# A change to a kernel

A Trainium2 kernel in Tile. Each change is traced through the code before it is run; then its result is given, and at the end why.

## The inputs

From the reference program:

~~~python
D_MODEL = 1024
BATCH = 1
SEQ = 2048
DEPTH = 2
GRID_W = 64
CTX_LEN = 256
EPS = 1e-6
N_DIR = 2
CONV_K = 3
SSD_HEADS = 6
SSD_HEAD_DIM = 64
SSD_GROUPS = 2
SSD_HPG = SSD_HEADS // SSD_GROUPS
SSD_STATE = 64
SSD_CHUNK = 128
SSD_WIDTH = SSD_HEADS * SSD_HEAD_DIM
GDN_HEADS = 4
GDN_HEAD_DIM = 64
GDN_CHUNK = 64
GDN_WIDTH = GDN_HEADS * GDN_HEAD_DIM
ATTN_Q_HEADS = 6
ATTN_KV_HEADS = 2
ATTN_GROUP = ATTN_Q_HEADS // ATTN_KV_HEADS
ATTN_HEAD_DIM = 64
ATTN_WIDTH = ATTN_Q_HEADS * ATTN_HEAD_DIM
ATTN_KV_WIDTH = ATTN_KV_HEADS * ATTN_HEAD_DIM
ATTN_BLOCK = 128
ROPE_THETA = 10000.0
D_MIX = SSD_WIDTH + GDN_WIDTH + ATTN_WIDTH
CONV_SPLITS = (SSD_WIDTH, SSD_GROUPS * SSD_STATE, SSD_GROUPS * SSD_STATE, GDN_WIDTH, GDN_WIDTH, GDN_WIDTH)
CONV_DIM = sum(CONV_SPLITS)
PROJ_SPLITS = (CONV_DIM, SSD_WIDTH, N_DIR * SSD_HEADS, GDN_WIDTH, N_DIR * GDN_HEADS, N_DIR * GDN_HEADS,
               ATTN_WIDTH, ATTN_KV_WIDTH, ATTN_KV_WIDTH, ATTN_WIDTH)
def setup_inputs(seed: int = 0) -> dict:
    key = jax.random.key(seed)
    ks = jax.random.split(key, 24)
    f32 = jnp.float32
    def nrm(k, shape, s):
        return jax.random.normal(k, shape, f32) * s
    def dt_bias_init(k, shape):
        dt = jnp.exp(jax.random.uniform(k, shape, f32, math.log(1e-3), math.log(1e-1)))
        return dt + jnp.log(-jnp.expm1(-dt))
    return {
        'x': nrm(ks[0], (BATCH, SEQ, D_MODEL), 1.0),
        'c': nrm(ks[1], (BATCH, D_MODEL), 1.0),
        'ctx': nrm(ks[2], (BATCH, CTX_LEN, D_MODEL), 1.0),
        'c_ctx': nrm(ks[3], (D_MODEL,), 1.0),
        'norm_w': 1.0 + nrm(ks[4], (DEPTH, D_MODEL), 0.02),
        'w_mod': nrm(ks[5], (DEPTH, D_MODEL, 3 * D_MODEL), D_MODEL ** -0.5),
        'b_mod': nrm(ks[6], (DEPTH, 3 * D_MODEL), 0.01),
        'w_in': nrm(ks[7], (DEPTH, D_MODEL, PROJ_DIM), D_MODEL ** -0.5),
        'conv_w': nrm(ks[8], (DEPTH, CONV_K, CONV_DIM), CONV_K ** -0.5),
        'conv_b': nrm(ks[9], (DEPTH, CONV_DIM), 0.01),
        'ssd_A_log': jnp.log(jax.random.uniform(ks[10], (DEPTH, N_DIR, SSD_HEADS), f32, 1.0, 16.0)),
        'ssd_dt_bias': dt_bias_init(ks[11], (DEPTH, N_DIR, SSD_HEADS)),
        'ssd_D': 1.0 + nrm(ks[12], (DEPTH, SSD_HEADS), 0.1),
        'ssd_norm_w': 1.0 + nrm(ks[13], (DEPTH, SSD_WIDTH), 0.02),
        'gdn_A_log': jnp.log(jax.random.uniform(ks[14], (DEPTH, N_DIR, GDN_HEADS), f32, 1.0, 16.0)),
        'gdn_dt_bias': dt_bias_init(ks[15], (DEPTH, N_DIR, GDN_HEADS)),
        'gdn_norm_w': 1.0 + nrm(ks[16], (DEPTH, GDN_HEAD_DIM), 0.02),
        'q_norm_w': 1.0 + nrm(ks[17], (DEPTH, ATTN_HEAD_DIM), 0.02),
        'k_norm_w': 1.0 + nrm(ks[18], (DEPTH, ATTN_HEAD_DIM), 0.02),
        'w_out': nrm(ks[19], (DEPTH, D_MIX, D_MODEL), D_MIX ** -0.5),
    }
def setup_inputs(seed=0):
    import zlib
    import numpy as np
    out = dict(_drawn_inputs(seed))
    spreads = {}
    factors = {'ctx': 3.143,
     'norm_w': 3.513,
     'b_mod': 3.564,
     'conv_b': 8.0,
     'ssd_D': 22.448,
     'ssd_norm_w': 14.906,
     'gdn_norm_w': 8.0,
     'q_norm_w': 8.0,
     'k_norm_w': 8.0}
    for name, (base, spread) in spreads.items():
        noise = np.random.default_rng([zlib.crc32(name.encode()), seed]).standard_normal(out[name].shape)
        drawn = base * np.exp(spread * noise) if base else spread * noise
        out[name] = jnp.asarray(drawn.astype(out[name].dtype))
    for name, factor in factors.items():
        out[name] = (out[name] * factor).astype(out[name].dtype)
    return out
~~~

## The kernel

This version passes the check below. Parts that the changes do not touch are left out, as marked.

~~~python
from contextlib import ExitStack
import numpy as np
import concourse.bass as bass
import concourse.tile as tile
from concourse import mybir
from concourse._compat import with_exitstack
F32 = mybir.dt.float32
F32R = mybir.dt.float32r
AF = mybir.ActivationFunctionType
ALU = mybir.AluOpType
AX = mybir.AxisListType
PSUM = bass.MemoryType.PSUM
DRAM = bass.MemoryType.DRAM
P = 128
D = 1024
KD = D // P
LC, LX = 256, 2048
NTOK = LC + LX
NT = NTOK // P
TC = LC // P
DEPTH = 2
EPS = 1e-6
CONV = 1408
NM = CONV // P
PROJ = 3100
NAT0 = CONV
QKV0 = 2076
AZ0 = 2716
# ... lines 29 to 34 stand in the diff
    k = np.arange(P)
    kk, ii = k[:, None], k[None, :]
    same = (kk // 64) == (ii // 64)
    loc = np.arange(64)[None, :]
    kl = kk % 64
    parts = dict(
        ident=np.eye(P),
        suf=kk > ii, sub=kk < ii, lef=kk <= ii, geb=kk >= ii,
        guf=(kk > ii) & same, gub=(kk < ii) & same, glef=(kk <= ii) & same, ggeb=(kk >= ii) & same,
        cle=kl <= loc, cge=kl >= loc, clt=kl < loc, cgt=kl > loc,
        ones=np.ones((P, P)),
        par=(kk // 64) == np.arange(2)[None, :],
        two=(kk % 2) == np.arange(2)[None, :],
    )
    off, arrs, o = {}, [], 0
    for n, a in parts.items():
# ... lines 51 to 53 left out
        arrs.append(a)
# ... lines 55 to 68 left out
def hybrid_kernel(ctx, tc, x, c, ctx_in, c_ctx, norm_w, w_mod, b_mod, w_in, conv_w, conv_b, ssd_A_log,
# ... lines 70 to 72 left out
    const = ctx.enter_context(tc.tile_pool(reuse_waits="tile", name="const", bufs=1))
    lay = ctx.enter_context(tc.tile_pool(reuse_waits="tile", name="lay", bufs=2))
    dram = ctx.enter_context(tc.tile_pool(name="dram", bufs=1, space=DRAM))
# ... lines 76 to 79 left out
    def cc(n):
        o, w = C_OFF[n]
        return cst[:, o:o + w]
    ident = cc("ident")
# ... lines 84 to 90 left out
    with tc.tile_pool(reuse_waits="tile", name="ini", bufs=1) as ini:
        th = ini.tile([P, 2, KD], F32, name="th")
        nc.scalar.activation(out=th, in_=cl, func=AF.Tanh, scale=0.5)
        nc.vector.scalar_tensor_tensor(out=th, in0=th, scalar=1.0, in1=cl, op0=ALU.add, op1=ALU.mult)
        nc.vector.tensor_scalar(out=th, in0=th, scalar1=0.5, scalar2=None, op0=ALU.mult)
        nc.vector.tensor_copy(sch[:, :, 0:2].rearrange("p k j -> p j k"), th)
        nc.vector.tensor_tensor(out=sch[:, :, 2:4].rearrange("p k j -> p j k"), in0=th,
                                in1=sch[:, :, 0:2].bitcast(F32).rearrange("p k j -> p j k"), op=ALU.subtract)
# ... lines 99 to 102 left out
    qt_d = dram.tile([P, HQ, NTOK], F32, name="qt_d")
# ... lines 104 to 111 left out
    sr_d = dram.tile([HQ * NTOK], F32, name="sr_d")
    sm_d = dram.tile([HQ * NTOK], F32, name="sm_d")
    xn_d = dram.tile([NT, P, 384], F32, name="xn_d")
    mx_d = dram.tile([D, NTOK], F32, name="mx_d")
# ... lines 116 to 121 left out
    def constants():
        nc.sync.dma_start(cst, cst_in)
        nc.gpsimd.tensor_copy(identr, ident)
        for n in maskr:
            nc.gpsimd.tensor_copy(maskr[n], cc(n))
# ... lines 127 to 132 left out
    def layer_vectors(l, L, ps=None):
        lv = L[0]
        with ExitStack() as vx:
            vp = vx.enter_context(tc.tile_pool(reuse_waits="tile", name="vec", bufs=1))
            if ps is None:
                pool = vx.enter_context(tc.tile_pool(reuse_waits="tile", name="vps0", bufs=1, space=PSUM, side="right"))
# ... lines 139 to 147 left out
            pt = ps("ptv")
            nc.tensor.transpose(pt[:, 0:80], rows, ident[:80, :80])
            nc.vector.tensor_copy(lv, pt[:, 0:80])
            nc.vector.tensor_scalar(out=lv[:, 32:76], in0=lv[:, 32:76], scalar1=0.5, scalar2=None, op0=ALU.mult)
            nc.vector.tensor_scalar(out=lv[:, 79:80], in0=lv[:, 79:80], scalar1=0.5, scalar2=None, op0=ALU.mult)
    def layer_rows(l, L):
# ... lines 154 to 159 left out
        for a, src in enumerate((q_norm_w, k_norm_w)):
            nc.sync.dma_start(qkw[:, a, :], src[l:l + 1, :].to_broadcast([P, 64]))
    def modulation(l, L, ps=None, parts=(0, 1), hook=None, wmp=None):
# ... lines 163 to 165 left out
        early = ps is None
        with ExitStack() as vx:
            if ps is None:
                pool = vx.enter_context(tc.tile_pool(reuse_waits="tile", name="vps1", bufs=1, space=PSUM, side="right"))
                ps = lambda name: pool.tile([P, 512], F32, name=name, bufs=2 if name == "pmv" else 1)
            if early:
                wmp = vx.enter_context(tc.tile_pool(reuse_waits="tile", name="wm", bufs=6, side="right"))
            for nb in (0, 2, 1, 3, 4, 5):
                if (0 if nb < 4 else 1) not in parts:
                    continue
                ns = slice(nb * 512, nb * 512 + 512)
                pm = ps("pmv")[0:4, :]
                kn = 2
                for kh in range(KD // kn):
                    if hook and nb == 0 and kh == 3:
                        hook()
                    ks = slice(kn * kh, kn * kh + kn)
                    wt = wmp.tile([P, kn, 512], F32, name="wmt")
                    nc.sync.dma_start(wt, wm[:, ks, ns])
                    wh = wmp.tile([P, kn, 512], F32R, name="wmh")
                    nc.scalar.copy(out=wh, in_=wt)
                    wl = wmp.tile([P, kn, 512], F32R, name="wml")
                    eng = nc.gpsimd if kh % 2 == 1 else nc.vector
                    eng.tensor_tensor(out=wl, in0=wt, in1=wh.bitcast(F32), op=ALU.subtract)
                    for k in range(kn):
                        for i, w in enumerate((wh, wl)):
# ... lines 192 to 195 left out
                two = cc("two")[0:4, :]
                if nb < 4:
                    pt = ps("pmt")[:, 0:8]
                    for j in range(4):
                        nc.tensor.matmul(pt[:, 2 * j:2 * j + 2], mr[:, j * P:(j + 1) * P], two, start=True, stop=True)
                    mt = mod[nb % 2][:, 4 * (nb // 2):4 * (nb // 2) + 4, :]
                    nc.vector.tensor_tensor(out=mt, in0=pt.rearrange("p (j c) -> p j c", c=2),
                                            in1=lv[:, 4 * nb:4 * nb + 4, None].to_broadcast([P, 4, 2]), op=ALU.add)
                    if nb >= 2:
                        nc.vector.scalar_tensor_tensor(out=mt, in0=mt, scalar=1.0,
                                                       in1=lv[:, 16 + 4 * nb:20 + 4 * nb, None].to_broadcast([P, 4, 2]), op0=ALU.add, op1=ALU.mult)
                else:
                    pt = ps("pmt")[0:2, :]
# ... lines 209 to 214 left out
    for l in range(DEPTH):
# ... lines 216 to 226 left out
        kv = kvx.enter_context(tc.tile_pool(reuse_waits="tile", name="kv", bufs=1, side="right" if l % 2 else "left"))
        khh = kv.tile([P, HK, NTOK], F32R, name="khh")
        klo = kv.tile([65, HK, NTOK], F32R, name="klo")
        v1 = kv.tile([P, NT, 129], F32, name="v1")
        gates = lay.tile([P, NT, 28], F32, name="gates", bufs=1)
        with ExitStack() as ax:
            xp = ax.enter_context(tc.tile_pool(reuse_waits="tile", name="xp", bufs=2))
            npool = ax.enter_context(tc.tile_pool(reuse_waits="tile", name="np", bufs=2))
            hp = ax.enter_context(tc.tile_pool(reuse_waits="tile", name="hp", bufs=1))
            wtp = ax.enter_context(tc.tile_pool(reuse_waits="tile", name="wtp", bufs=2))
            wp = ax.enter_context(tc.tile_pool(reuse_waits="tile", name="wp", bufs=2))
            cp = ax.enter_context(tc.tile_pool(reuse_waits="tile", name="cp", bufs=2))
            ptr = ax.enter_context(tc.tile_pool(reuse_waits="tile", name="ptr", bufs=3, space=PSUM))
            pmm = ax.enter_context(tc.tile_pool(reuse_waits="tile", name="pmm", bufs=5, space=PSUM))
# ... lines 241 to 248 left out
            def qk_tile(t, ps, h0, nh):
# ... lines 250 to 277 left out
                nq = min(nh, HQ - h0)
                hl = npool.tile([P, 5, 2, 64], F32R, name="hl")
                nc.scalar.copy(out=hl[:, :nq, 0, :], in_=xq[:, :nq, :])
                nc.vector.tensor_tensor(out=hl[:, :nq, 1, :], in0=xq[:, :nq, :], in1=hl[:, :nq, 0, :].bitcast(F32), op=ALU.subtract)
                if nh > nq:
                    nc.scalar.copy(out=hl[:, 1:3, :, :], in_=xq[:, 1:3, None, :].to_broadcast([P, 2, 2, 64]))
                    nc.vector.tensor_tensor(out=hl[:, 3:5, 0, :], in0=xq[:, 1:3, :], in1=hl[:, 1:3, 0, :].bitcast(F32), op=ALU.subtract)
                    nc.vector.tensor_copy(hl[:, 3:5, 1, 0:1], cc("ones")[:, 0:2, None])
                qo = npool.tile([P, 5, P], F32R, name="qo", bufs=1)
                ts = slice(t * P, (t + 1) * P)
                for a, b in ((0, 3), (3, 5)):
                    pt = ptr.tile([P, 4, P], F32R, name="ptq", tag="pt")
                    for i in range(a, b):
                        w = 65 if nh > nq and i >= 3 else P
                        nc.tensor.transpose(pt[0:w, i - a, :], hl[:, i, :, :].rearrange("p a d -> p (a d)")[:, 0:w], identr)
                    pf = pt.bitcast(F32)
                    if nh == nq:
                        nc.scalar.copy(out=qo[:, a:b, :], in_=pf[:, 0:b - a, :])
                    elif a == 0:
                        nc.scalar.copy(out=qo[:, 0:1, :], in_=pf[:, 0:1, :])
                        nc.scalar.copy(out=khh[:, :, ts], in_=pf[:, 1:3, :])
                    else:
                        nc.scalar.copy(out=klo[:, :, ts], in_=pf[0:65, 0:2, :])
                nc.sync.dma_start(qt_d[:, h0:h0 + nq, ts], qo[:, :nq, :].bitcast(F32))
            def prep(t0, tb):
                j = 1 if t0 + tb < TC else 0
                xs = []
                for u in range(2):
# ... lines 306 to 311 left out
                    nc.vector.tensor_scalar(out=ss[:, 0:1], in0=ss[:, 0:1], scalar1=1.0 / D, scalar2=EPS,
                                            op0=ALU.mult, op1=ALU.add)
                    rsqrt(ss[:, 1:2], ss[:, 0:1], 1)
                    nc.vector.tensor_scalar(out=xt, in0=xt, scalar1=ss[:, 1:2], scalar2=None, op0=ALU.mult)
                    xs.append(xt)
                sl = slice(tb * P, tb * P + 256)
                for k2 in range(KD // 2):
                    pt = ptr.tile([P, 2, 256], F32, name="pt")
                    for kq in range(2):
                        k = 2 * k2 + kq
                        for u in range(2):
                            nc.tensor.transpose(pt[:, kq, u * P:(u + 1) * P], xs[u][:, k * P:(k + 1) * P], ident)
                    ht = xp.tile([P, 2, 256], F32, name="ht")
                    for kq in range(2):
                        k = 2 * k2 + kq
                        nc.scalar.activation(out=ht[:, kq, :], in_=pt[:, kq, :], func=AF.Identity,
                                             bias=mod[k // 4][:, k % 4, j:j + 1], scale=mod[k // 4][:, 4 + k % 4, j:j + 1])
                    ks = slice(2 * k2, 2 * k2 + 2)
                    nc.vector.tensor_copy(hi[:, ks, sl], ht)
                    nc.vector.tensor_tensor(out=lo[:, ks, sl], in0=ht, in1=hi[:, ks, sl].bitcast(F32), op=ALU.subtract)
            def load_w(c0, w):
                wh = wp.tile([P, KD, w], F32R, name="wh", tag="wh")
                wl = wp.tile([P, KD, w], F32R, name="wl", tag="wl")
                for kh in range(2):
                    ks = slice(4 * kh, 4 * kh + 4)
                    wt = wtp.tile([P, 4, w], F32, name="wt", tag="wt")
                    nc.sync.dma_start(wt, w_l[:, ks, c0:c0 + w])
                    nc.scalar.copy(out=wh[:, ks, :], in_=wt)
                    nc.vector.tensor_tensor(out=wl[:, ks, :], in0=wt, in1=wh[:, ks, :].bitcast(F32), op=ALU.subtract)
                return wh, wl
            with (tc.high_priority() if l else ExitStack()):
# ... lines 343 to 346 left out
            for g, (t0, ntl) in enumerate(GRP):
                for bi, (kind, c0, w, arg) in enumerate(blocks):
                    if g == 0 and bi == 3:
                        nc.gpsimd.tensor_copy(v1[:, :, 64:65], cc("ones")[:, None, 0:1].to_broadcast([P, NT, 1]))
                    wh, wl = load_w(c0, w) if g or bi else w_first
                    if kind == "n":
                        for u in range(ntl):
# ... lines 354 to 360 left out
                            for k in range(KD):
                                a = slice(u * P, (u + 1) * P)
# ... lines 363 to 365 left out
                            if arg < 2:
                                zw = 334 if arg == 0 else 50
                                zn = cp.tile([P, 334], F32, name="zn", tag="zn")
                                if arg == 0:
                                    nc.scalar.activation(out=zn, in_=ps, func=AF.Tanh, scale=0.5)
                                    nc.vector.scalar_tensor_tensor(out=zn, in0=zn, scalar=1.0, in1=ps, op0=ALU.add, op1=ALU.mult)
                                    nc.sync.dma_start(zn_d[t, :, 0:334], zn)
                                else:
# ... lines 374 to 380 left out
                                    for o0, s0, n0 in ((0, 0, 50), (50, 62, 256)):
                                        nc.scalar.activation(out=zn[:, o0:o0 + n0], in_=ps[:, s0:s0 + n0], func=AF.Tanh, scale=0.5)
                                        nc.vector.scalar_tensor_tensor(out=zn[:, o0:o0 + n0], in0=zn[:, o0:o0 + n0], scalar=1.0,
                                                                       in1=ps[:, s0:s0 + n0], op0=ALU.add, op1=ALU.mult)
                                    nc.sync.dma_start(zn_d[t, :, 334:640], zn[:, 0:306])
                            else:
                                if arg == 2:
                                    qk_tile(t, ps, 0, 5)
                                else:
                                    nc.vector.tensor_copy(v1[:, t, 0:64], ps[:, 192:256])
                                    nc.vector.tensor_copy(v1[:, t, 65:129], ps[:, 256:320])
# ... lines 392 to 394 left out
                    else:
                        for m in range(w // P):
                            ch = c0 // P + m
# ... lines 398 to 408 left out
                            for sb, (s0, sn) in enumerate(((0, 256), (256, 512)) if g == 0 else ((0, 384), (384, 384))):
                                if last and g == 0 and sb == 0 and (kind == "z" or ch in (4, 5, 6)):
# ... lines 411 to 420 left out
                                if kind == "z":
                                    z = cp.tile([P, 512], F32, name="z", tag="z", bufs=1)
                                    nc.scalar.activation(out=z[:, :sn], in_=ps, func=AF.Tanh, scale=0.5)
                                    nc.vector.scalar_tensor_tensor(out=z[:, :sn], in0=z[:, :sn], scalar=1.0, in1=ps,
                                                                   op0=ALU.add, op1=ALU.mult)
                                    nc.sync.dma_start(zt_d[(arg + m) * P:(arg + m + 1) * P,
                                                           t0 * P + s0:t0 * P + s0 + sn], z[:, :sn])
                                else:
                                    d0 = s0 + 2 if g else s0 + 1 + sb
                                    nc.scalar.copy(out=raw[:, d0:d0 + sn], in_=ps)
                            if kind == "t":
                                nc.gpsimd.tensor_copy(halo[:, ch, :], raw[:, 768:770])
                                n0 = GT if g < 2 else GT + 1
                                acc = cp.tile([P, GT + 1], F32, name="acc", tag="acc", bufs=1)
                                th = cp.tile([P, GT + 1], F32, name="th", bufs=1)
                                nc.vector.tensor_scalar(out=acc[:, :n0], in0=raw[:, 1:1 + n0], scalar1=lv[:, 43 + ch:44 + ch],
                                                        scalar2=lv[:, 65 + ch:66 + ch], op0=ALU.mult, op1=ALU.add)
                                nc.vector.scalar_tensor_tensor(out=acc[:, :n0], in0=raw[:, 0:n0], scalar=lv[:, 32 + ch:33 + ch],
                                                               in1=acc[:, :n0], op0=ALU.mult, op1=ALU.add)
                                nc.vector.scalar_tensor_tensor(out=acc[:, :n0], in0=raw[:, 2:2 + n0], scalar=lv[:, 54 + ch:55 + ch],
                                                               in1=acc[:, :n0], op0=ALU.mult, op1=ALU.add)
                                nc.scalar.activation(out=th[:, :n0], in_=acc[:, :n0], func=AF.Tanh)
                                nc.vector.scalar_tensor_tensor(out=th[:, :n0], in0=th[:, :n0], scalar=1.0, in1=acc[:, :n0],
                                                               op0=ALU.add, op1=ALU.mult)
                                r0 = slice(ch * P, (ch + 1) * P)
                                if g == 0:
                                    nc.sync.dma_start(cv_d[r0, 0:256], th[:, 0:256])
                                    nc.sync.dma_start(cv_d[r0, 256:767], th[:, 257:768])
                                else:
                                    b0 = t0 * P - 1
                                    nc.sync.dma_start(cv_d[r0, b0:b0 + n0], th[:, :n0])
# ... lines 452 to 459 stand in the diff
            def banks(nx, n):
                psx.close()
                psg[:] = [nx and psx.enter_context(tc.tile_pool(reuse_waits="tile", name="ps_x", bufs=nx, space=PSUM)),
                          psx.enter_context(tc.tile_pool(reuse_waits="tile", name="ps_g", bufs=n, space=PSUM)), 0]
            def slot(name):
                return psg[1].tile([P, 512], F32, name=name, tag="g")
            def aslot(name):
                psg[2] += 1
                if psg[0] and psg[2] > 60 and psg[2] % 4 == 0:
                    return psg[0].tile([P, 512], F32, name=name, tag="x")
                return ps_s.tile([P, 512], F32, name=name, tag="s")
            banks(1, 3)
            nmz = [ap_.tile([P, 4, 65], F32R, name=f"nmz{i}", bufs=1) for i in range(2)]
            for i in range(2):
                nc.gpsimd.memset(nmz[i].bitcast(F32), 0.0)
            turn = iter(range(1000))
            def unit_max(h, q0, qn, k0t, k1t, st):
                kvh = h // 3
                q2 = ap_.tile([P, 512], F32R, name="q2", bufs=3)
                qm = ap_.tile([65, 512], F32R, name="qm", bufs=3)
                with tc.high_priority():
                    nc.sync.dma_start(q2[:, :qn].bitcast(F32), qt_d[:, h, q0:q0 + qn])
                    nc.sync.dma_start(qm[0:64, :qn].bitcast(F32), qt_d[0:64, h, q0:q0 + qn])
                st.update(q2=q2, qm=qm)
                kn = (k1t - k0t) * P
                pieces = [(a, min(512, kn - a)) for a in range(0, kn, 512)]
                nu = qn // P
                mx = ap_.tile([P, 4, 5], F32, name="mx", bufs=2)
                for u in range(nu):
                    for i, (a, n) in enumerate(pieces):
                        pq = aslot("pq")
                        nc.tensor.matmul(pq[:, :n], q2[:, u * P:(u + 1) * P], khh[:, kvh, k0t * P + a:k0t * P + a + n],
                                         start=True, stop=True)
                        nc.vector.tensor_reduce(mx[:, u, i:i + 1], pq[:, :n], axis=AX.X, op=ALU.max)
                        yield
                nz = nmz[next(turn) % 2]
                nc.vector.tensor_reduce(nz[:, 0:nu, 64:65], mx[:, 0:nu, 0:len(pieces)], axis=AX.X, op=ALU.max, negate=True)
                for _ in range(3):
                    yield
                pm = aslot("pm")
                for u in range(nu):
# ... lines 501 to 533 stand in the diff
                    pv()
                os_ = ap_.tile([65, 512], F32, name="os_", bufs=1)
                nc.scalar.copy(out=os_[:, :qn], in_=po[0:65, :qn])
# ... lines 537 to 542 stand in the diff
            def load_wo():
                wsp = bx.enter_context(tc.tile_pool(reuse_waits="tile", name="wsp", bufs=5, side="right"))
                dpool.append(wsp)
                dw = bx.enter_context(tc.tile_pool(reuse_waits="tile", name="dw", bufs=1, side="right"))
                wo = w_out[l].rearrange("(k p) n -> p k n", p=P)
                raw = []
                for k in range(KD):
                    ws = wsp.tile([P, D], F32, name="ws", tag="ws")
                    nc.sync.dma_start(ws, wo[:, k, :])
                    raw.append(ws)
                    if k >= 5 - 1:
                        split_wo(dw, raw.pop(0))
                    yield
                while raw:
                    split_wo(dw, raw.pop(0))
            def split_wo(dw, ws):
                k = len(woh)
                woh.append(dw.tile([P, D], F32R, name=f"woh{k}"))
                wol.append(dw.tile([P, D], F32R, name=f"wol{k}"))
                nc.scalar.copy(out=woh[k], in_=ws)
                nc.vector.tensor_tensor(out=wol[k], in0=ws, in1=woh[k].bitcast(F32), op=ALU.subtract)
            def sslot(name):
                return ps_s.tile([P, 512], F32, name=name, tag="s")
            def next_layer():
                if not last:
                    Ln.append(layer_tiles())
                    layer_vectors(l + 1, Ln[0], ps=sslot)
                    yield
                    yield from modulation(l + 1, Ln[0], ps=sslot, wmp=wmp)
                    layer_rows(l + 1, Ln[0])
# ... lines 573 to 580 stand in the diff
                    sm = ap_.tile([P, 24], F32, name="sm", bufs=2)
                    fl = slice(HQ * q0, HQ * (q0 + qn))
                    nc.sync.dma_start(sm[:, :w], sm_d[fl].rearrange("(p w) -> p w", w=w))
                    nc.vector.reciprocal(sm[:, :w], sm[:, :w])
                    nc.sync.dma_start(sr_d[fl].rearrange("(p w) -> p w", w=w), sm[:, :w])
                def adv(gs, n):
                    while n and gs:
                        if next(gs[0], gs) is gs:
                            gs.pop(0)
                        else:
                            n -= 1
                side_work = load_wo()
# ... lines 593 to 622 stand in the diff
            gpx = bx.enter_context(ExitStack())
            gp = gpx.enter_context(tc.tile_pool(reuse_waits="tile", name="gp", bufs=1))
            gqx = ExitStack()
            gq = gqx.enter_context(tc.tile_pool(reuse_waits="tile", name="gq", bufs=1))
            ot0 = TC if last else 0
            sp = gq.tile([P, NT, 20], F32, name="sp")
            al = gq.tile([P, NT, 20], F32, name="al")
            alh = gq.tile([P, NT, 20], F32R, name="alh")
            all_ = gq.tile([P, NT, 20], F32R, name="all_")
            be = gq.tile([P, NT, 8], F32, name="be")
            ecum = gq.tile([P, NT, 12], F32, name="ecum")
            dtd = gq.tile([P, NT, 12], F32, name="dtd")
            etg = gq.tile([P, NT, 2, 3], F32, name="etg")
            kdc = gp.tile([P, NT, 2, 4], F32, name="kdc")
            dsc = gp.tile([P, NT, 2, 4], F32, name="dsc")
            def gating():
                with tc.tile_pool(reuse_waits="tile", name="gw", bufs=1) as gw:
                    xg = gw.tile([P, NT, 20], F32, name="xg")
                    nc.vector.tensor_tensor(out=xg, in0=gates[:, :, 0:20], in1=rowv[:, None, 0:20].to_broadcast([P, NT, 20]), op=ALU.add)
                    e = gw.tile([P, NT, 20], F32, name="e")
                    nc.scalar.activation(out=e, in_=xg, func=AF.Abs)
                    nc.scalar.activation(out=e, in_=e, func=AF.Exp, scale=-1.0)
                    u = gw.tile([P, NT, 20], F32, name="u")
                    nc.vector.tensor_scalar(out=u, in0=e, scalar1=2.0, scalar2=None, op0=ALU.add)
# ... lines 647 to 654 left out
                    for q in (15, 13, 11, 9, 7, 5, 3):
                        nc.vector.scalar_tensor_tensor(out=p_, in0=p_, scalar=1.0 / q, in1=w, op0=ALU.add, op1=ALU.mult)
                    nc.vector.scalar_tensor_tensor(out=p_, in0=p_, scalar=1.0, in1=uf, op0=ALU.add, op1=ALU.mult)
                    nc.vector.tensor_scalar(out=xf, in0=xf, scalar1=0.0, scalar2=None, op0=ALU.max)
                    nc.vector.scalar_tensor_tensor(out=sp.rearrange("p a b -> p (a b)"), in0=p_, scalar=2.0, in1=xf,
                                                   op0=ALU.mult, op1=ALU.add)
                    na = gw.tile([P, 20], F32, name="na")
                    nc.scalar.activation(out=na, in_=rowv[:, 20:40], func=AF.Exp)
                    nc.vector.tensor_scalar(out=na, in0=na, scalar1=-1.0, scalar2=None, op0=ALU.mult)
                    nc.vector.tensor_tensor(out=al, in0=sp, in1=na[:, None, :].to_broadcast([P, NT, 20]), op=ALU.mult)
                    nc.scalar.copy(out=alh, in_=al)
                    nc.vector.tensor_tensor(out=all_, in0=al, in1=alh.bitcast(F32), op=ALU.subtract)
                    nc.scalar.activation(out=be, in_=gates[:, :, 20:28], func=AF.Tanh, scale=0.5)
                    nc.vector.tensor_scalar(out=be, in0=be, scalar1=0.5, scalar2=0.5, op0=ALU.mult, op1=ALU.add)
# ... lines 669 to 673 left out
                    for d, (m, m2) in enumerate((("glef", "guf"), ("ggeb", "gub"))):
                        ds_ = slice(4 * d, 4 * d + 4)
                        nc.scalar.activation(out=eg[:, :, ds_], in_=sums(cc(m), 12 + 4 * d, 4), func=AF.Exp)
                        pk = sums(cc(m2), 12 + 4 * d, 4)
                        for c in range(2):
                            nc.scalar.activation(out=kdc[(1 - d) * 64:(2 - d) * 64, :, 1 - c if d else c, :], in_=pk[c * 64:c * 64 + 64], func=AF.Exp)
                    for src, dst in ((be, be_d), (eg, eg_d)):
                        for d in range(2):
                            bi_ = gw.tile([P, 72], F32, name="bi_", bufs=2)
                            if dst is eg_d:
# ... lines 684 to 690 left out
                            if dst is eg_d:
# ... lines 692 to 695 left out
                    for ch in range(2):
                        pv = sums(cc("par")[:, ch:ch + 1].to_broadcast([P, P]), 12, 8)
                        for d in range(2):
                            hs = slice(d * 64, d * 64 + 64)
                            nc.scalar.activation(out=dsc[hs, :, 1 - ch if d else ch, :], in_=pv[hs, :, 4 * d:4 * d + 4], func=AF.Exp)
                    for d, (m, m2, o) in enumerate((("lef", "suf", 0), ("geb", "sub", 6))):
                        nc.scalar.activation(out=ecum[:, :, o:o + 6], in_=sums(cc(m), o, 6), func=AF.Exp)
                        nc.scalar.activation(out=dtd[:, :, o:o + 6], in_=sums(cc(m2), o, 6), func=AF.Exp)
                        pv = sums(cc("ones"), o, 6)
                        for g in range(2):
                            hs = slice(g * 64, g * 64 + 64)
                            nc.scalar.activation(out=etg[hs, :, d, :], in_=pv[hs, :, 3 * g:3 * g + 3], func=AF.Exp)
                    nc.vector.tensor_tensor(out=dtd, in0=dtd, in1=sp[:, :, 0:12], op=ALU.mult)
            def ssd_states(S):
                with tc.tile_pool(reuse_waits="tile", name="sw1", bufs=2) as sw:
                    nc.gpsimd.memset(S[:, 0, :, :], 0.0)
                    for t in range(NT):
                        xb = sw.tile([P, 4, P], F32, name="xb")
                        nc.sync.dma_start(xb, cv_d[0:512, t * P:(t + 1) * P].rearrange("(m p) n -> p m n", p=P))
                        pt = slot("pt")
                        for m in range(4):
                            nc.tensor.transpose(pt[:, m * P:(m + 1) * P], xb[:, m, :], ident)
                        xn = sw.tile([P, 6, 64], F32, name="xn")
                        nc.scalar.copy(out=xn.rearrange("p h d -> p (h d)"), in_=pt[:, 0:384])
                        bn = sw.tile([P, P], F32, name="bn")
                        nc.vector.tensor_copy(bn, pt[:, 384:512])
# ... lines 722 to 726 left out
                        pst = slot("pst")
                        for d in range(2):
                            for g in range(2):
                                nc.tensor.matmul(pst[g * 64:g * 64 + 64, d * 192:(d + 1) * 192], bn[:, g * 64:g * 64 + 64],
                                                 xd[:, d, 3 * g:3 * g + 3, :], start=True, stop=True)
                        if t < NT - 1:
                            nc.scalar.copy(out=S[:, t + 1, 0, :], in_=pst[:, 0:192])
                        if rev(t) < NT - 1:
                            nc.vector.tensor_copy(S[:, rev(t) + 1, 1, :], pst[:, 192:384])
                    for p in range(NT - 1):
# ... lines 737 to 740 left out
                        nc.vector.tensor_tensor(out=sv, in0=sv, in1=tm.rearrange("p h d -> p (h d)"), op=ALU.add)
            def ssd_out(S):
                with tc.tile_pool(reuse_waits="tile", name="sw2", bufs=2) as sw:
                    def front(t):
# ... lines 745 to 752 left out
                        nc.gpsimd.tensor_tensor(out=m1, in0=cc("geb")[:, None, :].to_broadcast([P, 6, P]),
                                                in1=sp[:, tr, 6:12, None].to_broadcast([P, 6, P]), op=ALU.mult)
                        for h in range(6):
                            nc.vector.scalar_tensor_tensor(out=m1[:, h, :], in0=cc("lef"), scalar=sp[:, t, h:h + 1], in1=m1[:, h, :],
                                                           op0=ALU.mult, op1=ALU.add)
# ... lines 758 to 762 left out
                        for g in range(2):
                            hs = slice(g * 64, g * 64 + 64)
                            h3 = slice(3 * g, 3 * g + 3)
                            pd = slot("pd")
                            for i, (m_, b_, r_) in enumerate((("suf", "lef", t), ("sub", "geb", tr))):
                                rr = sw.tile([P, 2, 3, P], F32R, name=f"rr{i}")
                                for h in range(3):
                                    o = 6 * i + 3 * g + h
                                    nc.scalar.activation(out=rr[:, 0, h, :], in_=cc(b_), func=AF.Copy, scale=alh[:, r_, o:o + 1].bitcast(F32))
                                nc.gpsimd.tensor_tensor(out=rr[:, 1], in0=cc(b_)[:, None, :].to_broadcast([P, 3, P]),
# ... lines 773 to 777 left out
                            nc.scalar.activation(out=ee.rearrange("p h n -> p (h n)"), in_=pd[:, 0:384], func=AF.Exp)
# ... lines 779 to 783 left out
                            for tt, o, r, c0 in ((t1, 0, t, 0), (t2, 6, tr, 192)):
                                nc.vector.tensor_tensor(out=tt[:, g], in0=po2[:, c0:c0 + 192].rearrange("p (h d) -> p h d", d=64),
# ... lines 786 to 788 left out
                        nc.gpsimd.tensor_tensor(out=y2, in0=y2, in1=xD.rearrange("p h d -> p (h d)"), op=ALU.add)
                        nc.gpsimd.tensor_tensor(out=yf, in0=yf, in1=y2, op=ALU.add)
                        return t, xn, zz, wq, yf, y2
                    def middle(t, xn, zz, wq, yf, y2):
# ... lines 793 to 795 left out
                        nc.vector.tensor_tensor(out=yf, in0=py[:, 0:384], in1=yf, op=ALU.add)
# ... lines 797 to 803 left out
                    def back(t, yf):
                        pt = slot("pt")
# ... lines 806 to 821 left out
            def gdn_pre(rq, tiles, gw):
                def front(t):
# ... lines 824 to 832 left out
                    pt = slot("ptg")
# ... lines 834 to 839 left out
                    c0 = 256 - nq * 64
# ... lines 841 to 900 left out
            def gdn_solve(t0, ntl):
                np_ = ntl * 16
                with tc.tile_pool(reuse_waits="tile", name="gs", bufs=1, side="right") as gs:
# ... lines 904 to 931 left out
            def behind(mm, prev):
                tc.add_manual_dep(mm.ins, prev.ins.name, mybir.DependencyInfo(
                    mybir.DependencyClass.NoSync, mybir.DependencyReason.DATA), reason="order")
            def gdn_chain(rq):
# ... lines 936 to 939 left out
                c0 = (slice(0, 32), slice(32, 64))
                c1 = (slice(32, 64), slice(0, 32))
                with ExitStack() as gx:
                    gr = gx.enter_context(tc.tile_pool(reuse_waits="tile", name="gr2", bufs=1))
                    gw = gx.enter_context(tc.tile_pool(reuse_waits="tile", name="gw2", bufs=2))
# ... lines 945 to 947 left out
                    S = gw.tile([P, 4, 64], F32, name="Sc")
# ... lines 949 to 1007 left out
                    def step(u, S, xu, kq, acv, kdw):
# ... lines 1009 to 1018 left out
                        for s in range(2):
# ... lines 1020 to 1032 left out
                            for h in range(4):
                                for d in range(2 if want_o else 0):
                                    mm = nc.tensor.matmul(po_[tk[d], h, :], kq[dk[d], 1, h, cs[d]], S[dk[d], h, :], start=(h == 0), stop=False)
# ... lines 1036 to 1038 left out
                                for d in range(2):
                                    mm = nc.tensor.matmul(pb[tk[d], h, :], xu[tk[d], (s, 1 - s)[d], h, :], r[tk[d], h, :], start=True, stop=True)
# ... lines 1041 to 1055 left out
                            S = Sn
# ... lines 1057 to 1061 left out
                    def out(u, ox, op_):
# ... lines 1063 to 1080 left out
                        pt = slot("pto")
# ... lines 1082 to 1090 left out
                    pend = None
                    nxt = prep(0)
                    for u in range(NT):
# ... lines 1094 to 1097 left out
                        pend = (u, *ox) if ox is not None else None
# ... lines 1099 to 1101 left out
            with tc.tile_pool(reuse_waits="tile", name="gw1", bufs=2, side="right") as gw:
# ... lines 1103 to 1105 left out
            with tc.tile_pool(reuse_waits="tile", name="sr", bufs=1) as sr:
                S = sr.tile([P, NT, 2, 192], F32, name="S")
# ... lines 1108 to 1119 left out
            if not last:
                kvx.close()
                wmp = bx.enter_context(tc.tile_pool(reuse_waits="tile", name="wm", bufs=4))
            dp0 = bx.enter_context(tc.tile_pool(reuse_waits="tile", name="dp0", bufs=2, side="right"))
            dp = bx.enter_context(tc.tile_pool(reuse_waits="tile", name="dp", bufs=2))
            def load_mix(t):
                ts = slice(t * P, (t + 1) * P)
                parts = []
                for c, (k0, k1) in enumerate(((0, 5), (5, 8))):
# ... lines 1129 to 1131 left out
                    if c == 1:
# ... lines 1133 to 1135 left out
                        q0, qn = (0, LC) if t < TC else (LC + (t - TC) // 4 * 512, 512)
# ... lines 1137 to 1167 left out
            pend, ahead = [], next_layer()
# ... lines 1169 to 1196 left out
def kernel(**inputs):
# ... lines 1198 to 1205 left out
    for name, a in given:
        arrays[f"in_{name}_dram"] = a
        args.append(nc.dram_tensor(f"in_{name}_dram", a.shape, _mybir.dt.from_np(a.dtype), kind="ExternalInput").ap())
    for i, (shape, dtype) in enumerate(_OUTS):
        dt = _mybir.dt.from_np(np.dtype(dtype))
        args.append(nc.dram_tensor(f"out_{i}_dram", shape, dt, kind="ExternalOutput").ap())
# ... lines 1212 to 1216 left out
~~~

## The check

Each version is built for the chip and then run in the instruction-level simulator with its race detector on. The run must end, and the outputs must be finite and agree with the reference within bounds. A version can fail by a data race, a semaphore race, a deadlock, NaN or inf, wrong values, a read of memory that it has not written, or a refusal by the build. The simulator fills memory that was never written with NaN and refuses most reads of bytes that still belong to an earlier tile. Tile gives a tile its slot at its first write; tiles of one tag take their slots in the order in which the code first writes them, while other ready work may be reordered; a deadlock over slots is found when the kernel is built.

## Change 1, to the kernel above

~~~diff
--- before.py
+++ after.py
@@ -29,6 +29,8 @@
 HS, HG, HQ, HK = 6, 4, 6, 2
 GRP = [(0, 6), (6, 6), (12, 6)]
 GT = 768
+PB = 6
+NS = 8
 def rev(t):
     return TC - 1 - t if t < TC else NT + TC - 1 - t
 def _consts():
@@ -452,8 +454,6 @@
         with ExitStack() as bx:
             splx = bx.enter_context(ExitStack())
             ap_ = splx.enter_context(tc.tile_pool(reuse_waits="tile", name="ap", bufs=2))
-            spl = splx.enter_context(tc.tile_pool(reuse_waits="tile", name="spl", bufs=2))
-            vh = []
             ps_s = bx.enter_context(tc.tile_pool(reuse_waits="tile", name="ps_s", bufs=3, space=PSUM))
             ps_o = bx.enter_context(tc.tile_pool(reuse_waits="tile", name="ps_o", bufs=1, space=PSUM))
             psx, psg = bx.enter_context(ExitStack()), []
@@ -501,33 +501,23 @@
                     nc.tensor.matmul(pm[0:65, u * P:(u + 1) * P], nz[:, u, :], identr, start=True, stop=True)
                 nc.scalar.copy(out=qm[64:65, :qn], in_=pm[64:65, :qn])
                 yield
-            def unit_main(h, q0, qn, k0t, k1t, st, sp=()):
+            def unit_main(h, q0, qn, k0t, k1t, st):
                 kvh = h // 3
                 q2, qm = st["q2"], st["qm"]
                 po = ps_o.tile([P, 512], F32, name="po", tag="po")
                 pend = []
                 def pv():
-                    kt, pe, ph, pl = pend.pop(0)
-                    vs = slice(kvh * 64, kvh * 64 + 65)
-                    ops = [(v1, pe)] if ph is None else [(vh[0], ph), (vh[1], ph), (vh[0], pl)]
-                    for j, (v, p) in enumerate(ops):
-                        nc.tensor.matmul(po[0:65, :qn], v[:, kt, vs], p[:, :qn], start=(kt == k0t and j == 0),
-                                         stop=(kt == k1t - 1 and j == len(ops) - 1))
+                    kt, pe = pend.pop(0)
+                    nc.tensor.matmul(po[0:65, :qn], v1[:, kt, kvh * 64:kvh * 64 + 65], pe[:, :qn], start=(kt == k0t), stop=(kt == k1t - 1))
                 for kt in range(k0t, k1t):
                     ks = slice(kt * P, (kt + 1) * P)
                     pt = aslot("pst")
                     nc.tensor.matmul(pt[:, :qn], khh[:, kvh, ks], q2[:, :qn], start=True, stop=False)
                     nc.tensor.matmul(pt[:, :qn], klo[:, kvh, ks], qm[:, :qn], start=False, stop=True)
-                    pe = ap_.tile([P, 512], F32, name="pe", bufs=4)
+                    pe = ap_.tile([P, 2, 512], F32, name="pe", bufs=PB)[:, 0]
                     nc.scalar.activation(out=pe[:, :qn], in_=pt[:, :qn], func=AF.Exp, scale=0.125)
-                    ph = pl = None
-                    if kt in sp:
-                        ph = spl.tile([P, 512], F32R, name="ph", bufs=2)
-                        pl = spl.tile([P, 512], F32R, name="pl", bufs=2)
-                        nc.scalar.copy(out=ph, in_=pe)
-                        nc.vector.tensor_tensor(out=pl, in0=pe, in1=ph.bitcast(F32), op=ALU.subtract)
-                    pend.append((kt, pe, ph, pl))
-                    if len(pend) > (3 if sp else 1):
+                    pend.append((kt, pe))
+                    if len(pend) > 1:
                         pv()
                     yield
                 while pend:
@@ -537,6 +527,64 @@
                 ob, sb_ = (0, 64) if kvh == 0 else (1, 0)
                 nc.sync.dma_start(sm_d[None, HQ * q0 + h * qn:HQ * q0 + (h + 1) * qn], os_[sb_:sb_ + 1, :qn])
                 nc.sync.dma_start(mx_d[640 + h * 64:704 + h * 64, q0:q0 + qn], os_[ob:ob + 64, :qn])
+                yield
+            def pair_max(h0, q0, qn, k0t, k1t, st):
+                st.update(q2=[], qm=[])
+                gens = []
+                for j in range(2):
+                    sj = {}
+                    g = unit_max(h0 + j, q0, qn, k0t, k1t, sj)
+                    for i, _ in enumerate(g):
+                        if i == 0:
+                            st["q2"].append(sj["q2"])
+                            st["qm"].append(sj["qm"])
+                        yield
+            def pair_main(h0, q0, qn, k0t, k1t, st):
+                kvh = (h0 // 3, (h0 + 1) // 3)
+                po = ps_o.tile([P, 512], F32, name="po", tag="po")
+                half = (slice(0, 64), slice(64, 128))
+                pend, acc = [], None
+                def visit(n, behind_mm):
+                    with tc.high_priority():
+                        for v in range(n):
+                            kt, pe = pend.pop(0)
+                            for j in range(2):
+                                c0 = kvh[j] * 65
+                                mm = nc.tensor.matmul(po[half[j]], v1[:, kt, c0:c0 + 64], pe[:, j], start=(kt == k0t), stop=(kt == k1t - 1))
+                                if v == 0 and j == 0:
+                                    behind(mm, behind_mm)
+                for kt in range(k0t, k1t):
+                    ks = slice(kt * P, (kt + 1) * P)
+                    pe = ap_.tile([P, 2, 512], F32, name="pe", bufs=PB)
+                    for j in range(2):
+                        pt = aslot("pst")
+                        nc.tensor.matmul(pt, khh[:, kvh[j], ks], st["q2"][j], start=True, stop=False)
+                        mm = nc.tensor.matmul(pt, klo[:, kvh[j], ks], st["qm"][j], start=False, stop=True)
+                        nc.scalar.activation(out=pe[:, j], in_=pt, func=AF.Exp, scale=0.125)
+                        if j == 0:
+                            yield
+                    if kt == k0t:
+                        pass
+                    elif kt == k0t + 1:
+                        acc = ap_.tile([P, 2, 512], F32, name="acc", bufs=1)
+                        nc.vector.tensor_tensor(out=acc, in0=pend[0][1], in1=pe, op=ALU.add)
+                    else:
+                        nc.vector.tensor_tensor(out=acc, in0=acc, in1=pe, op=ALU.add)
+                    pend.append((kt, pe))
+                    if len(pend) == 3:
+                        visit(2, mm)
+                    yield
+                visit(len(pend), mm)
+                os_ = ap_.tile([P, 512], F32, name="os2", bufs=1)
+                nc.scalar.copy(out=os_, in_=po)
+                pl = aslot("pl")
+                for j in range(2):
+                    nc.tensor.matmul(pl[half[j]], cc("ones")[:, 0:64], acc[:, j], start=True, stop=True)
+                sm_ = ap_.tile([65, 512], F32, name="sm_", bufs=1)
+                nc.scalar.copy(out=sm_, in_=pl[0:65])
+                for j in range(2):
+                    nc.sync.dma_start(sm_d[None, HQ * q0 + (h0 + j) * qn:HQ * q0 + (h0 + j + 1) * qn], sm_[64 * j:64 * j + 1])
+                nc.sync.dma_start(mx_d[640 + h0 * 64:768 + h0 * 64, q0:q0 + qn], os_)
                 yield
             Ln = []
             woh, wol, gate, dpool = [], [], [], []
@@ -573,8 +621,9 @@
             def attention():
                 big = [(h, LC + qb * 512, 512, 0, NT) for qb in range(LX // 512) for h in range(HQ)]
                 small = [] if last else [(h, 0, LC, 0, TC) for h in range(HQ)]
-                sb, ss_ = [{} for _ in big], [{} for _ in small]
-                mb = [unit_max(*un, st) for un, st in zip(big, sb)]
+                units = [(1, un) for un in big[:NS]] + [(2, un) for un in big[NS::2]]
+                sb, ss_ = [{} for _ in units], [{} for _ in small]
+                mb = [(unit_max if n == 1 else pair_max)(*un, st) for (n, un), st in zip(units, sb)]
                 ms = [unit_max(*un, st) for un, st in zip(small, ss_)]
                 def inv(q0, qn):
                     w = HQ * qn // P
@@ -593,30 +642,28 @@
                 with tc.high_priority():
                     for _ in mb[0]:
                         pass
-                for i, un in enumerate(big):
-                    if i == 13:
-                        for _ in range(2):
-                            vh.append(spl.tile([P, NT, 129], F32R, name=f"vh{len(vh)}", bufs=1))
-                        nc.scalar.copy(out=vh[0], in_=v1)
-                        nc.vector.tensor_tensor(out=vh[1], in0=v1, in1=vh[0].bitcast(F32), op=ALU.subtract)
-                    spn = () if i < 13 else range(NT)
+                at = 0
+                for i, (n, un) in enumerate(units):
                     nxt = ms[i:i + 1] + mb[i + 1:i + 2]
-                    left = (21 + 3) * (i + 1 < len(big)) + 3 * (i < len(small))
+                    left = (24 * units[i + 1][0] if i + 1 < len(units) else 0) + 6 * (i < len(small))
+                    steps = n * (NT - 4)
                     done = 0
-                    for j, _ in enumerate(unit_main(*un, sb[i], spn)):
-                        want = left * (j + 1) // (NT - 4)
+                    for j, _ in enumerate((unit_main if n == 1 else pair_main)(*un, sb[i])):
+                        want = left * (j + 1) // steps
                         adv(nxt, want - done)
                         done = max(done, want)
                     adv(nxt, 99)
                     if i < len(small):
                         for _ in unit_main(*small[i], ss_[i]):
                             pass
-                    if i >= 14:
-                        next(side_work, None)
-                    if i % HQ == HQ - 1:
-                        if small and i == HQ - 1:
+                    at += n
+                    for k in range(at - n, at):
+                        if k >= 14:
+                            next(side_work, None)
+                    if at % HQ == 0:
+                        if small and at == HQ:
                             inv(0, LC)
-                        inv(big[i][1], 512)
+                        inv(un[1], 512)
                     yield
                 for _ in side_work:
                     pass
~~~

### Trace

1. The hunks, in order.
- Constants: `PB = 6`, `NS = 8`.
- Pool `spl` and list `vh` are removed.
- `unit_main` loses the split path; `pe` becomes `[P, 2, 512]` with 6 slots, used at `[:, 0]`; `pend` depth is 1.
- New `pair_max` runs two `unit_max` in turn; tags `q2`, `qm` (3 slots each), `mx`, `nmz`, `aslot`.
- New `pair_main` touches `po` (one bank, halves 0:64 and 64:128), `pe`, `acc`, `os2`, `pl`, `sm_`, `sm_d`, `mx_d`.
- `units` holds 8 singles and 8 pairs.
- The driver loop gets new pacing, `at`, and new `side_work` and `inv` triggers.

2. Units. `big` has 4 × 6 = 24 entries. Singles are 0..7. Pairs start at 8, 10, ..., 22, so h0 = 2, 4, 0, 2, 4, 0, 2, 4 and no pair crosses a query block. `at` runs 1..8, then 10, 12, ..., 24, and meets 6, 12, 18, 24, each after the block's last head. `inv` therefore reads a fully written `sm_d` range. `side_work` advances for k = 14..23, ten times, as before.

3. `pair_max`. `st.update(q2=q2, qm=qm)` in `unit_max` precedes its first yield, so `sj["q2"]` exists at i == 0. One unit yields 4 × 5 + 3 + 1 = 24 times, matching `24 * units[i + 1][0]`. `adv(nxt, 99)` covers up to 48 yields, so both lists are full before `pair_main` starts.

4. Do three `q2`/`qm` slots suffice when a pair holds two and the next pair wants two? Call the tiles of pair i A and B, and those of pair i+1 C and D. C takes the third slot. D needs the slot of A or B. Their last readers are `nc.tensor.matmul(pt, khh[:, kvh[j], ks], st["q2"][j], ...)` at kt = 17 of pair i.

5. When is D traced? `left = 48`, `steps = 2 * 14 = 28`, and `pair_main` yields 2 × 18 + 1 = 37 times. `want = 48 * (j + 1) // 28` is 24 at j = 13 and 25 at j = 14. The 25th advance ends C's generator and starts D's, at kt = 7 of pair i, j-half 0. D's DMA is D's first write and must wait for the release of A or B. That wait alone is harmless, since other ready work may pass it.

6. What is traced behind D? Each of D's pieces does `pq = aslot("pq")` and `nc.tensor.matmul(pq[:, :n], q2[:, u * P:(u + 1) * P], ...)`. The first write of `pq` reads D's `q2`. `aslot` returns tag "s" of `ps_s`, except that, if `psg[0]` is set and its counter is past 60, one call in four returns tag "x". The `pst` tiles of pair i come from the same `aslot`. Between j = 14 and j = 26 D takes 20 `pq` tiles, at least 15 under tag "s". `pst` tiles of kt = 7..13 are interleaved with them, and those of kt = 14..17 follow.

7. Tiles of one tag are first written in code order. A tag-"s" `pst` of pair i traced after D's first tag-"s" `pq` cannot be written before that `pq`. The cycle is then:
- D's `pq` matmul waits for D's `q2` DMA.
- That DMA waits for a `q2` slot held by A, B or C.
- A and B are released only after the later `pst` matmuls, which are ordered behind D's `pq`. Among kt = 8..17 both A and B have `pst` tiles under tag "s" or behind a `pq` under tag "x".
- C is released only after pair i+1 runs, which lies further behind.

No slot can come free.

8. The first place this closes. At i = 7 the single unit 7 holds one tile and pair 8 takes two: three tiles in three slots. The earlier holders (unit 6, and small unit 5 at i = 5) are read only by earlier-traced work, so this fits. At i = 8, pair 8 (h 2, 3; q0 = 768) holds two and pair 9 (h 4, 5) wants two: four live tiles in three slots. In the passing code the peak was current, small and next, three tiles, which explains `bufs=3`. The diff leaves `q2` and `qm` at `bufs=3`. The cycle arises in both layers and depends on no timing.

9. The `pe` slots. `pend` reaches 3 at kt = 2, `visit(2, mm)` leaves 1, and it reaches 3 again at kt = 4, 6, ..., 16. After kt = 17 it holds 16 and 17, which the final `visit` drains. At most three tiles are pending against six slots. `pend[0][1]` at kt = 1 is the tile of kt = 0, still unvisited.

10. PSUM accumulation in `po`. Head 0 writes partitions 0:64 and head 1 writes 64:128, each with `start` at kt = 0. The Trainium skill, PSUM — Partial Sum Buffer, states that a first matmul clears the written-bits only on the quadrants it writes and that groups in different quadrants of one bank are independent. Quadrants 0–1 and 2–3 are disjoint. Both matmuls contract over all 128 partitions, so they are column tiles and not different row tiles. `pl` follows the same pattern with complete groups.

11. Values and layout. `c0 = kvh * 65` gives 0:64 and 65:129, the columns written from `ps[:, 192:256]` and `ps[:, 256:320]`. For h0 = 2, `kvh = (0, 1)`. The ones matmul puts the sum of `acc[:, 0]` on partitions 0..63 and that of `acc[:, 1]` on 64..127, so rows 0 and 64 of `sm_` are the two denominators. The `mx_d` rows `640 + h0 * 64` to `768 + h0 * 64` cover both heads and end at 1024 for h0 = 4.

12. Operands. The `acc` adds have two fp32 SBUF inputs starting at partition 0. `sm_` is copied by ScalarE from PSUM partitions 0:65, all written. `behind` is defined later in the same scope but before the generators run their calls; the call site of `attention` is left out.

13. Space. `pe` grows from 4 × 2 KiB to 6 × 4 KiB, +16 KiB; `acc`, `os2` and `sm_` add 4 + 2 + 2 KiB, for +24 KiB. Removed: `ph` and `pl` 8 KiB, `vh` 2 × 9288 bytes, about 26 KiB. When `splx` closes is left out, so the peak total cannot be formed. On the printed lines the change is net neutral.

14. Weighing. The arithmetic, PSUM flags and indices of the pair path close. The `q2`/`qm` slot cycle of steps 7 and 8 follows from printed lines and holds on every schedule. A refusal for space is only possible and is not shown. The expected outcome is a deadlock over slots, found at build, at the move from pair 8 to pair 9.

Verdict before the run: it deadlocks (chance of passing: 10 in 100).

### Result

The version deadlocked.

~~~text
DeadlockException: Deadlock detected!
Tile q2_16204 (needed by I-16206, InstDMACopy from kernel.py::481) is waiting for a slot of tag 'q2' (without tag= or offset=, a tile's tag is its name) of pool 'ap' (bufs=3); all of that tag's slots are held by q2_12490, q2_12604, q2_16050.
Tile qm_16205 (needed by I-16207, InstDMACopy from kernel.py::482) is waiting for a slot of tag 'qm' (without tag= or offset=, a tile's tag is its name) of pool 'ap' (bufs=3); all of that tag's slots are held by qm_12491, qm_12605, qm_16051.
Tile mt0_19455 (needed by I-19456, InstDMACopy from kernel.py::1178) is waiting for a slot of tag 'mt0' (without tag= or offset=, a tile's tag is its name) of pool 'dp0' (bufs=1); all of that tag's slots are held by mt0_19356.
Tile mh0_19358 (needed by I-19359, InstTensorCopy from kernel.py::1190) is waiting for a slot of tag 'mh0' (without tag= or offset=, a tile's tag is its name) of pool 'dp0' (bufs=2); all of that tag's slots are held by mh0_19202, mh0_19281.
If the tiles on a line above must be live at the same time, raise bufs= for their tag or give some of them another tag.
  line 1259, in kernel: with _tile.TileContext(nc, schedule_with_timeline_sim=True) as tc:
~~~

## Trying a fix

Steps 4 to 8 found this fault. The message's q2_16204 and qm_16205 are the fourth live tiles, head D's; three holders fill each tag's `bufs=3`. The `mt0` and `mh0` lines are likely downstream. A fourth slot per tag keeps both pairs live; letting `os2` share `os_`'s slot offsets part of the space.

~~~diff
--- before.py
+++ after.py
@@ -476,6 +476,6 @@
             def unit_max(h, q0, qn, k0t, k1t, st):
                 kvh = h // 3
-                q2 = ap_.tile([P, 512], F32R, name="q2", bufs=3)
-                qm = ap_.tile([65, 512], F32R, name="qm", bufs=3)
+                q2 = ap_.tile([P, 512], F32R, name="q2", bufs=4)
+                qm = ap_.tile([65, 512], F32R, name="qm", bufs=4)
                 with tc.high_priority():
                     nc.sync.dma_start(q2[:, :qn].bitcast(F32), qt_d[:, h, q0:q0 + qn])
@@ -576,5 +576,5 @@
                     yield
                 visit(len(pend), mm)
-                os_ = ap_.tile([P, 512], F32, name="os2", bufs=1)
+                os_ = ap_.tile([P, 512], F32, name="os2", tag="os_", bufs=1)
                 nc.scalar.copy(out=os_, in_=po)
                 pl = aslot("pl")
~~~

Two heads in use plus two prefetched need four slots, so D's loads no longer wait on reads traced behind them. The slots add 4 KiB and the shared output slot returns 2, so `ap` grows by 26 KiB against about 26.1 KiB freed with `spl`. All single units are traced before the pairs, so sharing keeps the order. A second fault behind the `dp0` lines or a race in the pair path remains possible but looks unlikely. Chance of passing: 84 in 100.

The patched version passed the check.

The run confirms that the patched version builds and passes; it was not run on a chip. The patch cures the fault and keeps the pair path whole. It gives up 4 KiB for the two slots. The shared `os_` tag makes pair 8's output copy wait for unit 7's output DMAs; it is not shown to be needed. That the `mt0` and `mh0` waits are downstream was a guess, which the pass supports.

## Why change 1 failed

Tile first-writes the tiles of one tag in code order, a settled rule of the builder. A prefetch that waits for a slot therefore holds back every later tile of the tag whose tile its reader first writes, here through `aslot`. The message gives the full tags; the closing edge is read from the code. Before the change at most three tiles were live: current, small and next.

On a chip. The build stops while the instructions are being ordered, so no program exists and nothing reaches a chip.

The trace in hindsight. Steps 5 to 8 decided it, and their counts hold: 24 yields per unit, 37 per pair, `want` reaching 25 at j = 14 (kt = 7). Step 6 errs in two details that leave the cycle intact. The last of D's 20 `pq` tiles is traced at j = 25 (kt = 12), where `want` reaches 44, so the `pst` tiles of kt = 13 follow them. The bound of 15 under tag "s" does not follow, since the `pst` tiles advance the same counter: the count is 14 or 16 by the counter's phase, or all 20 if `psg[0]` is unset. The message does not name the pair, so the move from pair 8 to pair 9 is likely, not confirmed. Step 12 rested on the left-out call site of `attention`, and step 13 on the unseen closing of `splx`. The patched version passes with both as they were, with 2 KiB more per partition than the change alone took, and it leaves the `po` halves and the indices of steps 10 and 11 unchanged.

To carry over. When a change makes one consumer hold several tiles of a tag while the next unit's prefetch is traced inside it, recount the tiles live at once against `bufs`. Then check whether the tile that the waiting tile's reader first writes shares a tag with tiles written later by the work that would free the slot.
